# A change to a kernel

A Trainium2 kernel in raw Bass for eight cores. Each change is traced through the code before it is run; then its result is given, and at the end why.

## The inputs

From the reference program:

~~~python
D_MODEL = 1024
BATCH = 8
SEQ = 2048
DEPTH = 1
DEC_BATCH = 2
DEC_SEQ = 8192
GRID_W = 64
MIX_WIDTH = D_MODEL
ATT_WIDTH = MIX_WIDTH // 2
HEAD_DIM = 64
N_HEADS = ATT_WIDTH // HEAD_DIM
POOL_WIDTH = MIX_WIDTH - ATT_WIDTH
POOL_WINDOWS = (2, 4, 8, 16)
N_POOL = len(POOL_WINDOWS)
POOL_GROUP_DIM = POOL_WIDTH // N_POOL
IN_WIDTH = 3 * ATT_WIDTH + POOL_WIDTH
WIN_ROWS = 8
WIN_COLS = 16
D_FF = 2816
CONV_W = 3
EPS = 1e-6
def setup_inputs(seed: int = 0) -> dict:
    key = jax.random.key(seed)
    ks = jax.random.split(key, 24)
    nrm = jax.random.normal
    L, D, F = DEPTH, D_MODEL, D_FF
    f32 = jnp.float32
    conv_center = jnp.zeros((CONV_W, 1), f32).at[CONV_W // 2].set(1.0)
    return {
        "x_prompt": nrm(ks[0], (BATCH, SEQ, D), f32),
        "x_sample": nrm(ks[1], (DEC_BATCH, DEC_SEQ, D), f32),
        "c_prompt": nrm(ks[2], (BATCH, D), f32),
        "c_sample": nrm(ks[3], (DEC_BATCH, D), f32),
        "w_ada": nrm(ks[4], (L, D, 6 * D), f32) * (0.5 * D ** -0.5),
        "b_ada": nrm(ks[5], (L, 6 * D), f32) * 0.02,
        "norm1_g": 1.0 + 0.05 * nrm(ks[6], (L, D), f32),
        "norm2_g": 1.0 + 0.05 * nrm(ks[7], (L, D), f32),
        "w_in": nrm(ks[8], (L, D, IN_WIDTH), f32) * D ** -0.5,
        "q_norm_g": 1.0 + 0.05 * nrm(ks[9], (L, HEAD_DIM), f32),
        "k_norm_g": 1.0 + 0.05 * nrm(ks[10], (L, HEAD_DIM), f32),
        "rpb": 0.5 * nrm(ks[11], (L, N_HEADS, 2 * WIN_ROWS - 1, 2 * WIN_COLS - 1), f32),
        "w_pool": nrm(ks[12], (L, N_POOL, POOL_GROUP_DIM, POOL_GROUP_DIM), f32) * POOL_GROUP_DIM ** -0.5,
        "pool_scale": 1.0 + 0.1 * nrm(ks[13], (L, POOL_WIDTH), f32),
        "w_out": nrm(ks[14], (L, MIX_WIDTH, D), f32) * MIX_WIDTH ** -0.5,
        "w_up": nrm(ks[15], (L, D, 2 * F), f32) * D ** -0.5,
        "conv_w": conv_center[None] + 0.2 * nrm(ks[16], (L, CONV_W, 2 * F), f32),
        "conv_b": 0.02 * nrm(ks[17], (L, 2 * F), f32),
        "w_down": nrm(ks[18], (L, F, D), f32) * F ** -0.5,
    }
~~~

## The kernel

This version passes the check below. Parts that the changes do not touch are left out, as marked.

~~~python
import numpy as np
import ml_dtypes
from contextlib import ExitStack
import concourse.bass as bass
import concourse.mybir as mybir
from concourse.bass_utils import run_bass_kernel_spmd
F32 = mybir.dt.float32
BF16 = mybir.dt.bfloat16
AF = mybir.ActivationFunctionType
ALU = mybir.AluOpType
D = 1024
NKC = 8
NH = 8
HD = 64
FF = 2816
NJ = 22
# ... lines 17 to 19 left out
NEG = -30000.0
POOL_WINDOWS = (2, 4, 8, 16)
# ... lines 22 to 27 stand in the diff
DN_LAG = 13
# ... lines 29 to 44 stand in the diff
    if gk < 0 or gk >= seq_rows:
        return False
    rs = min(max(gq - 4, 0), seq_rows - 8)
# ... lines 48 to 114 stand in the diff
    M = np.zeros((4, 128, 128), np.float32)
    TS = seq_rows * 64
    src = {}
# ... lines 118 to 120 left out
    for gi, w in enumerate(POOL_WINDOWS):
        for i in range(8):
            for x in range(16):
# ... lines 124 to 127 left out
                hi = min(max(t - w // 2 + w, 0), TS)
# ... lines 129 to 131 left out
                if kind == 0:
                    M[gi, 16 * i + x, 16 * i + x] -= 1.0
    return M
# ... lines 135 to 141 stand in the diff
    return np.concatenate(mats, axis=0).transpose(1, 0, 2).astype(ml_dtypes.bfloat16)
def host_tables(core):
    ch = core % 4
# ... lines 145 to 154 left out
def static_tables():
    ident = np.eye(128, dtype=np.float32)
    bones = np.zeros((128, 128), np.float32)
    bones[:64, :64] = 1
# ... lines 159 to 172 stand in the diff
            q, k = (0, 320 if gi == 4 else 512, (row + 1) * 64), (0, 512, row + 5)
        for c in range(4):
            items.append((gi, 'q', c) + q)
            items.append((gi, 'k', c) + k)
        if part == 1 and gi == 0:
            items += [(gi, 'x', c, 1, 16, 0) for c in range(4)]
    return items
def uv_items(part):
# ... lines 181 to 190 stand in the diff
class Slot:
    def __init__(self):
        self.qk = self.uv = self.norm = self.pp = None
        self.tr = []
# ... lines 195 to 198 left out
    for gi in range(len(GROUPS[part])):
# ... lines 200 to 210 left out
    for p, (gi, tiles, k) in enumerate(prs):
# ... lines 212 to 225 left out
    for t, at in norms:
# ... lines 227 to 230 left out
        gi, ch = pi // 4, pi % 4
        at = base[gi] + 4 + 2 * ch if ch < 2 else base[gi + 1] + 2 * ch - 4
# ... lines 233 to 237 left out
QK = [qk_items(0), qk_items(1)]
UV = [uv_items(0), uv_items(1)]
HPAIRS = [hpairs(0), hpairs(1)]
INSLOTS = [in_slots(0), in_slots(1)]
def pool_sources(part, pi):
    gi, ch = pi // 4, pi % 4
    G = len(GROUPS[part])
    src = [(pi, 28 if gi == 0 and ch == 0 else (36 if gi == G - 1 and ch == 3 else 0))]
# ... lines 246 to 253 left out
    else:
        src.append((pi - 3, 40 if gi == G - 1 else 20))
        if gi < G - 1:
            src.append((pi + 1, 24))
# ... lines 258 to 269 stand in the diff
def last_of_group(items, gi):
    return max(n for n, it in enumerate(items) if it[0] <= gi) + 1 if gi >= 0 else 0
# ... lines 272 to 289 left out
def build_nc():
    nc = bass.Bass("TRN2", target_bir_lowering=False)
    def din(name, shape, dt=F32):
        return nc.dram_tensor(name, list(shape), dt, kind="ExternalInput").ap()
# ... lines 294 to 297 left out
    wada_d = din("w_ada", [D, 6 * D])
    bada_d = din("b_ada2", [2, 6 * D])
# ... lines 300 to 306 stand in the diff
    wout_d = din("w_out", [D, D])
    wup_d = din("w_up", [D, 2 * FF])
    convw_d = din("convw", [128, 44 * 3])
# ... lines 310 to 316 stand in the diff
    i2_d = din("i2", [2, 2])
    gate_d = [nc.dram_tensor("gate%d" % i, [2, D], F32, kind="Internal").ap() for i in range(2)]
# ... lines 319 to 326 left out
    with stack:
        def sb(name, shape, dt):
            return stack.enter_context(nc.sbuf_tensor("s_" + name, list(shape), dt))
        def sem(name):
            return stack.enter_context(nc.semaphore(name))
# ... lines 332 to 336 left out
        ng = sb("ng", [128, 16], F32)
        qkg = sb("qkg", [128, 2], F32)
# ... lines 339 to 342 left out
        hbias = sb("hbias", [128, 16], F32)
        modF = sb("modF", [128, 64], F32)
# ... lines 345 to 351 stand in the diff
            if len(shape) == 2:
                return v.rearrange("p (a b) -> p a b", a=shape[0])
# ... lines 354 to 356 left out
        def abf(off_kb, shape):
            o = int(off_kb * KB)
            return shaped(arena[:, o:o + int(np.prod(shape))], shape)
        def af32(off_kb, shape):
            o = int(off_kb * KB)
            return shaped(arena[:, o:o + 2 * int(np.prod(shape))].bitcast(F32), shape)
        def bank(i, n=512):
            return ps[:, i * 512:i * 512 + n]
        wada_sb = [abf(0, [8, 1024]), abf(16, [8, 1024])]
# ... lines 366 to 393 stand in the diff
        x1 = [af32(o, [1024]) for o in (170, 174, 178, 72, 76)]
        otmp = [af32(80 + 4 * i, [1024]) for i in range(2)]
# ... lines 396 to 398 left out
        G = abf(165.25, [GSLOTS, 256])
# ... lines 400 to 409 left out
        cw = convw[:, :].rearrange("p (c k) -> p c k", k=3)
# ... lines 411 to 419 stand in the diff
        l_const = sem("l_const")
# ... lines 421 to 446 left out
        a_uv = sem("a_uv")
        p_pool = sem("p_pool")
        d_mix = sem("d_mix")
# ... lines 450 to 457 stand in the diff
        a_hP = sem("a_hP")
# ... lines 459 to 461 left out
        d_hcat = sem("d_hcat")
        p_S = sem("p_S")
        d_bias = sem("d_bias")
        a_P = sem("a_P")
        p_PV = sem("p_PV")
        a_lnden = sem("a_lnden")
        a_rden = sem("a_rden")
        d_cat = sem("d_cat")
# ... lines 470 to 503 left out
        def pe_program():
# ... lines 505 to 527 left out
            for part in range(2):
# ... lines 529 to 569 left out
                for sl in slots:
# ... lines 571 to 574 left out
                    if sl.qk is not None:
# ... lines 576 to 580 left out
                        for kc in range(8):
# ... lines 582 to 584 left out
                            elif kind == 'x':
                                src = hT[:, kc, 3, off, :]
                            ins = pe.matmul(bank(2 + n % 2)[:, 0:N], lhsT=win[:, kc, wcol:wcol + 128],
                                            rhs=src, start=(kc == 0), stop=(kc == 7))
                        ins.then_inc(p_qk, 1)
                    if todo is not None:
                        pool_map(todo)
# ... lines 592 to 603 stand in the diff
                        transposes(t, p, j)
                    if sl.qk is not None:
                        n = sl.qk
                        N = QK[part][n][4]
                        pe.wait_ge(a_qksq, q0 + n + 1)
                        if n >= 1:
                            pe.wait_ge(a_ln, q0 + n)
# ... lines 611 to 617 left out
                for pi in tail:
# ... lines 619 to 627 stand in the diff
                        for w, (ch, row, q) in enumerate(((3, 0, 63), (0, 33, 33 * 64))):
                            at = 2 * (h // 2) + w
                            ins = pe.matmul(bank(4 + h % 2)[:, at:at + 1],
                                            lhsT=kT[hs, h // 2, ch, 16 * row:16 * row + 128],
                                            rhs=qT[hs, h // 2, q:q + 1], start=True, stop=True)
                        ins.then_inc(p_hS, 1)
                    pe.wait_ge(a_hP, 2)
                    for h in range(8):
                        for w, t in enumerate((20, 16)):
                            at = 8 * (h % 2) + 2 * (h // 2) + w
                            ins = pe.matmul(bank(0)[:, at:at + 1],
# ... lines 639 to 677 stand in the diff
                order = out_order(part)
                pe.wait_ge(l_wout, 128 * (part + 1))
                for n in range(NS[part] + 2):
                    if n < NS[part]:
                        s = order[n]
                        M = 128 if s < 16 else 2
# ... lines 684 to 694 left out
                    if m >= 0:
# ... lines 696 to 700 left out
                        M = 128 if order[m] < 16 else 2
# ... lines 702 to 740 left out
        def act_program():
# ... lines 742 to 745 left out
            for part in range(2):
# ... lines 747 to 770 left out
                for sl in slots:
                    if sl.qk is not None:
                        n = sl.qk
                        N = QK[part][n][4]
                        act.wait_ge(p_qk, q0 + n + 1)
                        if n >= 2:
                            act.wait_ge(p_ss, q0 + n - 1)
                        act.activation(out=sq[n % 2][:, 0:N], in_=bank(2 + n % 2)[:, 0:N],
                                       func=AF.Square).then_inc(a_qksq, 1)
                    if sl.norm is not None:
# ... lines 781 to 787 stand in the diff
                                    if max(x for x, _ in pool_sources(part, pi)) < t
# ... lines 789 to 798 stand in the diff
                        n = sl.qk
                        N = QK[part][n][4]
                        act.wait_ge(p_ss, q0 + n + 1)
                        if n >= 2:
                            act.wait_ge(d_qk, q0 + n - 1)
                        act.activation(out=rs[n % 2][:, 0:N], in_=bank(4)[:, 0:N], func=AF.Ln,
                                       scale=1.0 / HD, bias=epsb[:, 1:2]).then_inc(a_ln, 1)
                    if sl.norm is not None:
                        row_rstd(sl.norm)
                    if sl.qk is not None:
                        act.wait_ge(a_ln, q0 + n + 1)
# ... lines 810 to 818 stand in the diff
                        act.activation(out=hPT[:, 8 * s:8 * s + 8], in_=bank(4 + s)[:, 0:8],
                                       func=AF.Exp).then_inc(a_hP, 1)
# ... lines 821 to 823 left out
                    act.activation(out=rh[0:64, :, 0, :], in_=Oh[64:128, :, 0, :], func=AF.Ln).then_inc(a_hln, 1)
                    act.activation(out=rh[64:128, :, 1, :], in_=Oh[0:64, :, 1, :], func=AF.Ln).then_inc(a_hln, 1)
                    act.wait_ge(a_hln, 2)
                    act.activation(out=rh[0:64, :, 0, :], in_=rh[0:64, :, 0, :], func=AF.Exp,
# ... lines 828 to 858 stand in the diff
                    k = 8 + n % 8
                    sc = stat[:, k * 2:k * 2 + 1]
                    sr = stat[:, k * 2 + 1:k * 2 + 2]
                    M = 128 if out_order(part)[n] < 16 else 2
# ... lines 863 to 897 left out
        def dve_program():
# ... lines 899 to 921 left out
            for part in range(2):
# ... lines 923 to 928 left out
                def modulate(p):
# ... lines 930 to 940 left out
                    ins.then_inc(d_hT, 1)
                def scale_qk(n):
                    _, kind, c, off, N, at = QK[part][n]
                    which = 0 if kind == 'q' else 1
                    dve.wait_ge(a_rs, q0 + n + 1)
                    src, scl = bank(2 + n % 2)[:, 0:N], rs[n % 2][:, 0:N]
# ... lines 947 to 953 stand in the diff
                        dst = kT[:, c, 3, 0:16]
                    dve.scalar_tensor_tensor(out=dst, in0=src, scalar=qkg[:, which:which + 1], in1=scl, op0=ALU.mult,
                                             op1=ALU.mult).then_inc(d_qk, 1)
# ... lines 957 to 977 left out
                for sl in slots + [Slot()]:
# ... lines 979 to 986 left out
                    last = sl
                for pi in tail:
# ... lines 989 to 997 stand in the diff
                        dve.tensor_tensor(out=bank(4 + s)[:, 0:8], in0=bank(4 + s)[:, 0:8], in1=hbias[:, 8 * s:8 * s + 8],
                                          op=ALU.add).then_inc(d_hbias, 1)
# ... lines 1000 to 1002 left out
                    for s in range(2):
# ... lines 1004 to 1034 stand in the diff
                if part == 0:
                    dve.memset(h2T[:, :, 0:1], 0.0)
                    dve.memset(h2T[:, :, 2049:2050], 0.0)
                dve.wait_ge(l_g1, 16 * (part + 1))
                for n in range(NS[part] + 3):
                    if n < NS[part]:
# ... lines 1041 to 1044 left out
                        M = 128 if out_order(part)[n] < 16 else 2
# ... lines 1046 to 1103 left out
        def pool_program():
# ... lines 1105 to 1116 left out
            def load_up(j):
                pool.dma_start(out=wup_u[j][:, :, 0:128],
                               in_=wup_v[:, :, j * 128:(j + 1) * 128]).then_inc(l_wup[j], 16)
                pool.dma_start(out=wup_u[j][:, :, 128:256],
                               in_=wup_v[:, :, FF + j * 128:FF + (j + 1) * 128]).then_inc(l_wup[j], 16)
            for part in range(2):
                n0 = before(NT, part)
                pre, slots, tail = INSLOTS[part]
                pool.dma_start(out=wpool, in_=wpool_v).then_inc(l_wpool, 16)
                def normalise(t):
                    pool.wait_ge(a_rstd, n0 + t + 1)
                    pool.tensor_scalar(out=xn1[t % 4], in0=xt[t % 4], scalar1=stat[:, (t % 8) * 2 + 1:(t % 8) * 2 + 2],
# ... lines 1129 to 1157 stand in the diff
                    load_up(j)
                for n in range(NS[part]):
                    M = 128 if out_order(part)[n] < 16 else 2
                    pool.wait_ge(d_otmp, o0 + n + 1)
                    pool.wait_ge(l_x1[n % 5], 16 * (x1_use[part][n % 5] + n // 5 + 1))
                    pool.tensor_tensor(out=x1[n % 5][0:M, :], in0=x1[n % 5][0:M, :], in1=otmp[n % 2][0:M, :],
                                       op=ALU.add).then_inc(g_x1, 1)
# ... lines 1165 to 1193 left out
        def sp_program():
# ... lines 1195 to 1208 left out
            sp.wait_ge(d_modrow, 6)
            sp.dma_start(out=gate_d[1], in_=modrow[5][0:2, :]).then_inc(st_gate, 16)
            sp.wait_ge(st_gate, 32)
            stage_barrier(sp, 1)
            for part in range(2):
                n0 = before(NT, part)
# ... lines 1215 to 1239 stand in the diff
                               if s < 16 and m % 5 == slot and (p < part or m <= n))
                def load_x(n):
                    s = order[n]
# ... lines 1243 to 1250 stand in the diff
                stage_barrier(sp, 3 + 4 * part)
                for n in range(3, 5):
                    load_x(n)
                for n in range(NS[part]):
                    if order[n] < 16:
                        s = order[n]
                        sp.wait_ge(g_x1, o0 + n + 1)
                        sp.dma_start(out=x1_d[part][s * 128:(s + 1) * 128, :], in_=x1[n % 5]).then_inc(st_x1[n % 5], 16)
# ... lines 1259 to 1289 left out
def kernel(x_prompt, x_sample, c_prompt, c_sample, w_ada, b_ada, norm1_g, norm2_g,
           w_in, q_norm_g, k_norm_g, rpb, w_pool, pool_scale, w_out, w_up,
           conv_w, conv_b, w_down):
    f32 = np.float32
# ... lines 1294 to 1300 stand in the diff
    fm = lambda v: np.ascontiguousarray(A(v).reshape(-1, 128).T)
    ngv = np.concatenate([fm(A(norm1_g)[0]), fm(A(norm2_g)[0])], axis=1)
    qkg = np.stack([np.tile(A(q_norm_g)[0], 2), np.tile(A(k_norm_g)[0], 2)], axis=1)
    pscale = fm(A(pool_scale)[0])
    cw = A(conv_w)[0]
    convw = np.ascontiguousarray(cw.reshape(3, 44, 128).transpose(2, 1, 0)).reshape(128, 132)
# ... lines 1307 to 1313 stand in the diff
    for core in range(N_CORES):
        sb_, ch = core // 4, core % 4
        R0 = 32 * ch
# ... lines 1317 to 1330 left out
        m.update(xp=x_prompt[core], xs=xs.reshape(22 * 128, D), cT=np.ascontiguousarray(cT))
# ... lines 1332 to 1339 left out
~~~

## The check

Each version is built for the chip and then run in the instruction-level simulator with its race detector on. The run must end, and the outputs must be finite and agree with the reference within bounds. A version can fail by a data race, a semaphore race, a deadlock, NaN or inf, wrong values, a read of memory that it has not written, or a refusal by the build. The simulator fills memory that was never written with NaN and refuses most reads of bytes that still belong to an earlier tile.

## Change 1, to the kernel above

~~~diff
--- before.py
+++ after.py
@@ -22,6 +22,7 @@
 N_CORES = 8
 TROW0 = [0, -6]
 NT = [16, 21]
+NV = 21
 NS = [16, 17]
 FG = 8
 FUNITS = FG * NJ
@@ -29,16 +30,20 @@
 GSLOTS = 24
 SEQ_ROWS = [32, 128]
 KROWS = 41
-KR0 = [0, -5]
-QR0 = [0, -1]
+KR0 = -5
+QR0 = -1
 NQC = 34 * 64
 CHUNK_Q = [(0, 24), (8, 40), (24, 56), (40, 64)]
 CHUNK_TAB = [0, 24, 24, 56]
 TABW = 80
-SREAD = 4
-PVLAG = 3
-NORMLAG = 5
+NSB = 5
+NOB = 3
+PVLAG = 4
+NORMLAG = 6
 PTN = 8
+NTAB = 4
+NBH = 32
+NUNIT = 4 * NBH
 def row_valid(seq_rows, R0, qr_local, kr_local):
     gq = R0 + qr_local
     gk = R0 + kr_local
@@ -48,67 +53,48 @@
     return rs <= gk <= rs + 7
 def part_R0(part, core):
     return 0 if part == 0 else 32 * (core % 4)
-def key_tiles(part):
-    if part == 0:
-        return [dict(kr0=0, lo=0, hi=12, segs=[(0, 4, 15), (4, 8, 7)], special=[(15 + i, i) for i in range(4)]),
-                dict(kr0=8, lo=5, hi=20, segs=[(5, 15, 0)], special=[]),
-                dict(kr0=16, lo=13, hi=28, segs=[(13, 15, 0)], special=[]),
-                dict(kr0=24, lo=21, hi=32, segs=[(21, 8, 0), (29, 3, 19)], special=[(19 + i, 29 + i) for i in range(3)])]
-    return [dict(kr0=-4, lo=0, hi=8, segs=[(0, 4, 15), (4, 4, 11)], special=[(15 + i, i) for i in range(4)]),
-            dict(kr0=4, lo=0, hi=16, segs=[(0, 4, 19), (4, 12, 3)], special=[(19 + i, i) for i in range(4)]),
-            dict(kr0=12, lo=9, hi=24, segs=[(9, 15, 0)], special=[]),
-            dict(kr0=20, lo=17, hi=32, segs=[(17, 12, 0), (29, 3, 23)], special=[(23 + i, 29 + i) for i in range(3)]),
-            dict(kr0=28, lo=25, hi=32, segs=[(25, 4, 0), (29, 3, 26)], special=[(26 + i, 29 + i) for i in range(3)])]
-KT = [key_tiles(0), key_tiles(1)]
-TABR = [22, 29]
-NTL = [4 * len(KT[0]), 4 * len(KT[1])]
-def closing(part):
-    out = {}
-    for b in range(4):
-        last = max(T for T, kt in enumerate(KT[part]) if kt['lo'] < 8 * b + 8 and kt['hi'] > 8 * b)
-        out.setdefault(4 * last + 3, []).append(b)
-    return out
-CLOSING = [closing(0), closing(1)]
-def pv_pieces(part, T):
-    kt = KT[part][T]
-    cuts = sorted({kt['lo'], kt['hi']} | {r for r in (8, 16, 24) if kt['lo'] < r < kt['hi']})
-    return list(zip(cuts[:-1], cuts[1:]))
-def first_of_block(part, b):
-    return min(T for T, kt in enumerate(KT[part]) if kt['lo'] < 8 * b + 8 and kt['hi'] > 8 * b)
-def tab_rows(part):
-    rows = [(d, None) for d in range(-3, 12)] + [None] * (TABR[part] - 15)
-    for kt in KT[part]:
-        for tr, r in kt['special']:
-            rows[tr] = (r - kt['kr0'], (r, kt['kr0']))
-    return rows
+def table_rows(b):
+    near = [(4 + j, (b == 0 and j < 4) or (b == 3 and j > 4)) for j in range(8)]
+    far = [(j - 4, (b == 0 and j < 4) or (b == 3 and j > 4)) for j in range(0 if b == 0 else 1, 8)]
+    return near, far
+def far_first(b):
+    return 0 if b == 0 else 1
+TABR = 16
+VARIANT = [0, 1, 1, 2]
+VBLOCK = [0, 1, 3]
 def tab_mask(part, core):
     cols = np.arange(GRID_W)
     cs = np.clip(cols - WIN_COLS // 2, 0, GRID_W - WIN_COLS)
-    m = np.zeros((128, TABR[part], TABW), np.float32)
+    m = np.zeros((128, 3, TABR, TABW), np.float32)
     R0 = part_R0(part, core)
-    for tr, (d, sp) in enumerate(tab_rows(part)):
-        for i in range(8):
-            ok = (-4 <= i - d <= 3) if sp is None else row_valid(SEQ_ROWS[part], R0, sp[0], sp[1] + i)
-            if not ok:
-                m[16 * i:16 * i + 16, tr, :] = NEG
+    for v, b in enumerate(VBLOCK):
+        near, far = table_rows(b)
+        for k, (d, special) in enumerate(near + far):
+            kr0 = 8 * b - 4 if k < 8 else 8 * b + 4
+            for i in range(8):
+                ok = row_valid(SEQ_ROWS[part], R0, kr0 + d, kr0 + i) if special else -4 <= i - d <= 3
+                if not ok:
+                    m[16 * i:16 * i + 16, v, k, :] = NEG
     for ch in (0, 1, 3):
         q0, q1 = CHUNK_Q[ch]
         for x in range(16):
             kc = 16 * ch + x
             bad = ~((cs[q0:q1] <= kc) & (kc < cs[q0:q1] + WIN_COLS))
-            m[x::16, :, CHUNK_TAB[ch]:CHUNK_TAB[ch] + q1 - q0][:, :, bad] = NEG
-    return m.reshape(128, TABR[part] * TABW).astype(ml_dtypes.bfloat16)
-def tab_index(part):
-    dr = np.zeros((128, TABR[part], TABW), np.int64)
-    dc = np.zeros((128, TABR[part], TABW), np.int64)
+            m[x::16, :, :, CHUNK_TAB[ch]:CHUNK_TAB[ch] + q1 - q0][..., bad] = NEG
+    return m.astype(ml_dtypes.bfloat16)
+def tab_index():
+    dr = np.zeros((3, 128, TABR, TABW), np.int64)
+    dc = np.zeros((3, 128, TABR, TABW), np.int64)
     i = (np.arange(128) // 16)[:, None, None]
     x = (np.arange(128) % 16)[:, None, None]
-    d = np.array([r[0] for r in tab_rows(part)])[None, :, None]
-    dr[:] = np.clip(i - d + 7, 0, 14)
+    for v, b in enumerate(VBLOCK):
+        near, far = table_rows(b)
+        d = np.array([r[0] for r in near + far])
+        dr[v, :, :len(d), :] = np.clip(i - d[None, :, None] + 7, 0, 14)
     for ch in (0, 1, 3):
         q0, q1 = CHUNK_Q[ch]
-        dc[:, :, CHUNK_TAB[ch]:CHUNK_TAB[ch] + q1 - q0] = np.clip(16 * ch + x - np.arange(q0, q1)[None, None, :] + 15, 0, 30)
-    return dr.reshape(128, -1), dc.reshape(128, -1)
+        dc[:, :, :, CHUNK_TAB[ch]:CHUNK_TAB[ch] + q1 - q0] = np.clip(16 * ch + x - np.arange(q0, q1)[None, None, :] + 15, 0, 30)
+    return dr.reshape(3, 128, -1), dc.reshape(3, 128, -1)
 POOL_SRC = [(0, 0), (0, -1), (0, 1), (0, 3), (-8, 3), (0, -3), (8, -3)]
 def pool_matrix(row0, ch, seq_rows, kind):
     drow, dch = POOL_SRC[kind]
@@ -135,7 +121,7 @@
 def pool_matrices(part, core):
     R0 = part_R0(part, core)
     rows = SEQ_ROWS[part]
-    first, last = (0, 24) if part == 0 else (R0 - 4, R0 + 28)
+    first, last = R0 - 4, R0 + 28
     mats = [pool_matrix(4096, 1 if k < 3 else (0 if k < 5 else 3), 8192, k) for k in range(7)]
     mats += [pool_matrix(first, 0, rows, 0), pool_matrix(first, 0, rows, 3),
              pool_matrix(last, 3, rows, 0), pool_matrix(last, 3, rows, 5)]
@@ -159,14 +145,14 @@
     bones[64:, 64:] = 1
     return dict(ident=ident.astype(ml_dtypes.bfloat16), bones=bones.astype(ml_dtypes.bfloat16),
                 i2=np.eye(2, dtype=np.float32))
-GROUPS = [[[0, 1, 2, 3], [4, 5, 6, 7], [8, 9, 10, 11], [12, 13, 14, 15]],
+GROUPS = [[[0, 1], [2, 3, 4, 5], [6, 7, 8, 9], [10, 11, 12, 13], [14, 15]],
           [[0, 1, 2, 3, 4], [5, 6, 7, 8], [9, 10, 11, 12], [13, 14, 15, 16], [17, 18, 19, 20]]]
 def qk_items(part):
     items = []
     for gi, tiles in enumerate(GROUPS[part]):
         row = TROW0[part] + 2 * tiles[0]
         if part == 0:
-            q, k = (0, 512, row * 64), (0, 512, row)
+            q, k = (0, 128 * len(tiles), (row + 1) * 64), (0, 128 * len(tiles), row + 5)
         elif gi == 0:
             q, k = (5, 320, 0), (2, 512, 1)
         else:
@@ -181,10 +167,12 @@
     items = []
     for gi, tiles in enumerate(GROUPS[part]):
         r0 = 2 if part == 1 and gi == 0 else 0
-        items += [(gi, 'u', 4 * gi + ch, ch, r0) for ch in range(4)]
-        items += [(gi, 'v', 4 * gi + ch, ch, r0) for ch in range(4)]
+        nr = min(8, 2 * len(tiles))
+        p0 = 64 if part == 0 and gi == 0 else 0
+        items += [(gi, 'u', 4 * gi + ch, ch, r0, nr, p0) for ch in range(4)]
+        items += [(gi, 'v', 4 * gi + ch, ch, r0, nr, p0) for ch in range(4)]
         if part == 1 and gi == 0:
-            items.append((gi, 'v', 20, 3, 1))
+            items.append((gi, 'v', 20, 3, 1, 8, 0))
     return items
 def hpairs(part):
     return [(gi, tiles[k:k + 2], k) for gi, tiles in enumerate(GROUPS[part]) for k in range(0, len(tiles), 2)]
@@ -258,12 +246,10 @@
     return src
 def pool_kept(part, pi):
     gi, ch = pi // 4, pi % 4
-    if part == 0:
-        return 0, 8, 512 * gi + 16 * ch, None
     if gi == 0:
-        return 4, 8, 16 * ch, ((3, 15, 2048) if ch == 3 else None)
+        return 4, 8, 16 * ch, ((3, 15, 2048) if part == 1 and ch == 3 else None)
     if gi == 4:
-        return 0, 4, 1792 + 16 * ch, ((4, 0, 2049) if ch == 0 else None)
+        return 0, 4, 1792 + 16 * ch, ((4, 0, 2049) if part == 1 and ch == 0 else None)
     return 0, 8, 256 + 512 * (gi - 1) + 16 * ch, None
 def uv_index(part, kind, t):
     return next(n for n, it in enumerate(UV[part]) if it[1] == kind and it[2] == t)
@@ -300,7 +286,7 @@
     ng_d = din("ng", [128, 16])
     win_d = din("w_in", [D, 2048])
     qkg_d = din("qkg", [128, 2])
-    rpbT_d = [din("rpbT%d" % p, [NH, 128, TABR[p] * TABW]) for p in range(2)]
+    rpbT_d = din("rpbT", [NH, 3, 128, TABR * TABW])
     rpbH_d = din("rpbH", [128, 16])
     wpool_d = din("w_pool", [4, 128, 128])
     pscale_d = din("pscale", [128, 4])
@@ -310,7 +296,7 @@
     convb_d = din("convb", [128, 44])
     wdn_d = din("w_down", [FF, D])
     mpool_d = din("mpool", [2, 128, 44, 128], BF16)
-    tmask_d = [din("tmask%d" % p, [128, TABR[p] * TABW], BF16) for p in range(2)]
+    tmask_d = [din("tmask%d" % p, [128, 3, TABR, TABW], BF16) for p in range(2)]
     halov_d = din("halov", [128, 2])
     ident_d = din("ident", [128, 128], BF16)
     bones_d = din("bones", [128, 128], BF16)
@@ -345,7 +331,7 @@
         amod = sb("amod", [128, 32], F32)
         stat = sb("stat", [128, 64], F32)
         epsb = sb("epsb", [128, 2], F32)
-        arena = sb("arena", [128, 103680], BF16)
+        arena = sb("arena", [128, 105216], BF16)
         ps = stack.enter_context(nc.psum_tensor("ps", [128, 4096], F32))
         KB = 512
         def shaped(v, shape):
@@ -366,28 +352,28 @@
         modrow = [af32(132.25 + 4 * i, [1024]) for i in range(6)]
         brow = [af32(156.25 + 4 * i, [1024]) for i in range(6)]
         psF = bank(6, 64)
-        vaug = abf(0, [21, 4, 192])
+        vaug = abf(0, [NV, 4, 192])
         win = abf(32, [8, 2048])
         xt = [af32(64 + 4 * i, [1024]) for i in range(4)]
         xn1 = [abf(80 + 2 * i, [1024]) for i in range(4)]
         hTg = [abf(88, [8, 640]), abf(98, [8, 512])]
         ur = [abf(122.25 + i, [512]) for i in range(9)]
         mixT = abf(131.25, [4, 128])
-        sq = [abf(199.5 + i, [512]) for i in range(2)]
-        wpool = abf(201.5, [4, 128])
+        sq = [abf(202.5 + i, [512]) for i in range(2)]
+        wpool = abf(204.5, [4, 128])
         catA = abf(88, [4, 2050])
         catP = abf(106, [4, 2050])
         qT = abf(132.25, [4, NQC])
         kT = abf(149.25, [4, 4, KROWS * 16])
-        tab = [af32(o, [max(TABR), TABW]) for o in (170, 64, 73.5)]
-        tmask = abf(179.5, [max(TABR), TABW])
-        mpool = abf(184.5, [44, 128])
-        rs = [af32(195.5 + 2 * i, [512]) for i in range(2)]
+        tab = [af32(o, [TABR, TABW]) for o in (170, 175, 64, 69)]
+        tmask = abf(180, [3, TABR, TABW])
+        mpool = abf(187.5, [44, 128])
+        rs = [af32(198.5 + 2 * i, [512]) for i in range(2)]
         PT = [abf(122.25 + i, [512]) for i in range(PTN)]
         rd = [af32(83 + 2 * i, [512]) for i in range(2)]
         hPT = abf(130.25, [16])
         hrd = af32(130.5, [16])
-        wout = abf(186.5, [8, 1024])
+        wout = abf(187.5, [8, 1024])
         wup_u = [abf(32 + 4 * j if j < 8 else (4 * (j - 8) if j < 16 else 4 * j), [8, 256]) for j in range(NJ)]
         wdn_u = [abf(88 + 2 * j, [1024]) for j in range(NJ)]
         h2T = abf(132.25, [8, 2050])
@@ -411,9 +397,7 @@
         psT = ps[:, 0:1024].bitcast(BF16).rearrange("p (k t) -> p k t", k=8)
         def hbuf(part, gi):
             w = hTg[gi % 2]
-            n = 8
-            if gi == 0:
-                n = 2 * len(GROUPS[part][0])
+            n = 2 * len(GROUPS[part][gi])
             return w[:, :, 0:64 * n].rearrange("p k (h r x) -> p k h r x", h=4, x=16)
         def pT2(k):
             return ps[:, (4 + 2 * k) * 512:(6 + 2 * k) * 512].bitcast(BF16).rearrange("p (k t) -> p k t", k=8)
@@ -450,8 +434,9 @@
         p_wp = sem("p_wp")
         d_pcat = sem("d_pcat")
         g_ones = sem("g_ones")
+        g_pad = sem("g_pad")
         l_tmask = sem("l_tmask")
-        l_tab = [sem("l_tab%d" % i) for i in range(3)]
+        l_tab = [sem("l_tab%d" % i) for i in range(NTAB)]
         g_tab = sem("g_tab")
         p_hS = sem("p_hS")
         d_hbias = sem("d_hbias")
@@ -592,12 +577,12 @@
                         todo = None
                     if sl.uv is not None:
                         m = sl.uv
-                        _, kind, t, ch, r0 = UV[part][m]
+                        _, kind, t, ch, r0, nr, _ = UV[part][m]
                         col0 = 1536 if kind == 'u' else 1024
                         if m >= 2:
                             pe.wait_ge(a_uv, u0 + m - 1)
                         for kc in range(8):
-                            ins = pe.matmul(bank(5 + m % 2), lhsT=hT[:, kc, ch, r0:r0 + 8, :],
+                            ins = pe.matmul(bank(5 + m % 2)[0:16 * nr, :], lhsT=hT[:, kc, ch, r0:r0 + nr, :],
                                             rhs=win[:, kc, col0:col0 + 512], start=(kc == 0), stop=(kc == 7))
                         ins.then_inc(p_uv, 1)
                     for t, p, j in sl.tr:
@@ -619,9 +604,8 @@
                     pool_mix(pi)
                     pool_map(pi)
                 stage_barrier(pe, 2 + 4 * part)
-                s0 = 8 * NTL[0] * part
-                c0_ = 32 * part
-                NTP = NTL[part]
+                s0 = NUNIT * part
+                c0_ = NBH * part
                 if part == 1:
                     for h in range(8):
                         hs = slice(64 * (h % 2), 64 * (h % 2) + 64)
@@ -639,39 +623,41 @@
                                             lhsT=vaug[:, t, h // 2, 64 * (h % 2):64 * (h % 2) + 128],
                                             rhs=hPT[:, at:at + 1], start=True, stop=True)
                     ins.then_inc(p_hPV, 1)
-                for u in range(8 * NTP + PVLAG):
-                    if u < 8 * NTP:
-                        h, T, ch = u // NTP, u % NTP // 4, u % 4
-                        kt = KT[part][T]
+                for u in range(NUNIT + PVLAG):
+                    if u < NUNIT:
+                        b, h, ch = u // 32, u // 4 % 8, u % 4
                         hs = slice(64 * (h % 2), 64 * (h % 2) + 64)
                         q0, q1 = CHUNK_Q[ch]
-                        r0 = kt['kr0'] - KR0[part]
-                        n = (kt['hi'] - kt['lo']) * (q1 - q0)
-                        qv = qT[hs, h // 2, (kt['lo'] - QR0[part]) * 64:(kt['hi'] - QR0[part]) * 64]
-                        if u >= 4:
-                            pe.wait_ge(a_P, s0 + u - 3)
-                        pe.matmul(bank(4 + u % 4)[:, 0:n], lhsT=kT[hs, h // 2, ch, 16 * r0:16 * r0 + 128],
-                                  rhs=qv.rearrange("p (r x) -> p r x", x=64)[:, :, q0:q1], start=True,
-                                  stop=True).then_inc(p_S, 1)
+                        w = q1 - q0
+                        if u >= NSB:
+                            pe.wait_ge(a_P, s0 + u - NSB + 1)
+                        Sb = bank(NOB + u % NSB)
+                        qv = qT[hs, h // 2, 64 * (8 * b + 1):64 * (8 * b + 9)].rearrange("p (r x) -> p r x", x=64)
+                        j0 = far_first(b)
+                        pe.matmul(Sb[:, 0:8 * w], lhsT=kT[hs, h // 2, ch, 16 * (8 * b + 1):16 * (8 * b + 9)],
+                                  rhs=qv[:, :, q0:q1], start=True, stop=True)
+                        pe.matmul(Sb[:, 8 * w:(16 - j0) * w], lhsT=kT[hs, h // 2, ch, 16 * (8 * b + 9):16 * (8 * b + 17)],
+                                  rhs=qv[:, j0:8, q0:q1], start=True, stop=True).then_inc(p_S, 1)
                     v = u - PVLAG
                     if v >= 0:
-                        h, T, ch = v // NTP, v % NTP // 4, v % 4
+                        b, h, ch = v // 32, v // 4 % 8, v % 4
                         q0, q1 = CHUNK_Q[ch]
-                        lo = KT[part][T]['lo']
+                        w = q1 - q0
+                        j0 = far_first(b)
+                        bh = v // 4
+                        if ch == 0 and bh >= NOB:
+                            pe.wait_ge(d_cat, c0_ + bh - NOB + 1)
+                        elif ch == 0 and part == 1:
+                            pe.wait_ge(d_hcat, 2)
                         pe.wait_ge(a_P, s0 + v + 1)
-                        for ra, rb in pv_pieces(part, T):
-                            b = ra // 8
-                            first = T == first_of_block(part, b) and ch == 0
-                            if first and h > 0:
-                                pe.wait_ge(d_cat, c0_ + 4 * (h - 1) + b + 1)
-                            elif first and part == 1:
-                                pe.wait_ge(d_hcat, 2)
-                            O = bank(b).rearrange("p (r x) -> p r x", x=64)
-                            ins = pe.matmul(O[:, ra - 8 * b:rb - 8 * b, q0:q1],
-                                            lhsT=vaug[:, 4 * T + ch, h // 2, 64 * (h % 2):64 * (h % 2) + 128],
-                                            rhs=PT[v % PTN][:, (ra - lo) * (q1 - q0):(rb - lo) * (q1 - q0)],
-                                            start=first, stop=False, skip_group_check=True)
-                        ins.then_inc(p_PV, 1)
+                        O = bank(bh % NOB).rearrange("p (r x) -> p r x", x=64)
+                        vs = slice(64 * (h % 2), 64 * (h % 2) + 128)
+                        P = PT[v % PTN]
+                        pe.matmul(O[:, :, q0:q1], lhsT=vaug[:, 4 * b + ch, h // 2, vs], rhs=P[:, 0:8 * w],
+                                  start=(ch == 0), stop=False, skip_group_check=True)
+                        pe.matmul(O[:, j0:8, q0:q1], lhsT=vaug[:, 4 * b + 4 + ch, h // 2, vs],
+                                  rhs=P[:, 8 * w:(16 - j0) * w], start=False, stop=(ch == 3),
+                                  skip_group_check=True).then_inc(p_PV, 1)
                 stage_barrier(pe, 3 + 4 * part)
                 o0 = before(NS, part)
                 r0_ = before(NPAIR, part)
@@ -781,7 +767,9 @@
                         row_sum(sl.norm)
                     if sl.uv is not None:
                         m = sl.uv
-                        _, kind, t, _, _ = UV[part][m]
+                        _, kind, t, _, _, nr, p0 = UV[part][m]
+                        ub = bank(5 + m % 2)[0:16 * nr, :]
+                        us = slice(p0, p0 + 16 * nr)
                         act.wait_ge(p_uv, u0 + m + 1)
                         if kind == 'u':
                             done = [pi for pi in range(4 * len(GROUPS[part]))
@@ -789,10 +777,10 @@
                                     and min(x for x, _ in pool_sources(part, pi)) <= t - 9]
                             if done:
                                 act.wait_ge(p_pool, m0 + done[-1] + 1)
-                            act.copy(out=ur[t % 9], in_=bank(5 + m % 2)).then_inc(a_uv, 1)
+                            act.copy(out=ur[t % 9][us, :], in_=ub).then_inc(a_uv, 1)
                         else:
-                            act.copy(out=vaug[:, t, :, :].rearrange("p c (s d) -> p c s d", s=3)[:, :, 0:3:2, :],
-                                     in_=bank(5 + m % 2).rearrange("p (c s d) -> p c s d", c=4, s=2)).then_inc(a_uv, 1)
+                            act.copy(out=vaug[us, t, :, :].rearrange("p c (s d) -> p c s d", s=3)[:, :, 0:3:2, :],
+                                     in_=ub.rearrange("p (c s d) -> p c s d", c=4, s=2)).then_inc(a_uv, 1)
                     if sl.norm is not None:
                         row_ln(sl.norm)
                     if sl.qk is not None:
@@ -810,9 +798,8 @@
                         act.activation(out=rs[n % 2][:, 0:N], in_=rs[n % 2][:, 0:N], func=AF.Exp,
                                        scale=-0.5).then_inc(a_rs, 1)
                 stage_barrier(act, 2 + 4 * part)
-                s0 = 8 * NTL[0] * part
-                c0_ = 32 * part
-                NTP = NTL[part]
+                s0 = NUNIT * part
+                c0_ = NBH * part
                 if part == 1:
                     act.wait_ge(d_hbias, 2)
                     for s in range(2):
@@ -828,31 +815,29 @@
                                    scale=-1.0).then_inc(a_hrd, 1)
                     act.activation(out=rh[64:128, :, 1, :], in_=rh[64:128, :, 1, :], func=AF.Exp,
                                    scale=-1.0).then_inc(a_hrd, 1)
-                for u in range(8 * NTP + NORMLAG):
-                    if u < 8 * NTP:
-                        h, T, ch = u // NTP, u % NTP // 4, u % 4
-                        kt = KT[part][T]
-                        q0, q1 = CHUNK_Q[ch]
-                        n = (kt['hi'] - kt['lo']) * (q1 - q0)
+                for u in range(NUNIT + NORMLAG):
+                    if u < NUNIT:
+                        n = (16 - far_first(u // 32)) * (CHUNK_Q[u % 4][1] - CHUNK_Q[u % 4][0])
                         act.wait_ge(d_bias, s0 + u + 1)
                         if u >= PTN:
                             act.wait_ge(p_PV, s0 + u - PTN + 1)
-                        act.activation(out=PT[u % PTN][:, 0:n], in_=bank(4 + u % 4)[:, 0:n],
+                        act.activation(out=PT[u % PTN][:, 0:n], in_=bank(NOB + u % NSB)[:, 0:n],
                                        func=AF.Exp).then_inc(a_P, 1)
                     v = u - NORMLAG
-                    if v >= 0:
-                        h = v // NTP
-                        vh = slice(64 * (h % 2), 64 * (h % 2) + 64)
-                        dh = slice(64 - 64 * (h % 2), 128 - 64 * (h % 2))
-                        for blk in CLOSING[part].get(v % NTP, []):
-                            k = c0_ + 4 * h + blk
-                            act.wait_ge(p_PV, s0 + v + 1)
-                            if 4 * h + blk >= 2:
-                                act.wait_ge(d_cat, k - 1)
-                            act.activation(out=rd[k % 2][vh, :], in_=bank(blk)[dh, :], func=AF.Ln).then_inc(a_lnden, 1)
-                            act.wait_ge(a_lnden, k + 1)
-                            act.activation(out=rd[k % 2][vh, :], in_=rd[k % 2][vh, :], func=AF.Exp,
-                                           scale=-1.0).then_inc(a_rden, 1)
+                    if v >= 0 and v % 4 == 3:
+                        bh = v // 4
+                        h = bh % 8
+                        pr = c0_ // 2 + bh // 2
+                        rdp = rd[pr % 2]
+                        act.wait_ge(p_PV, s0 + v + 1)
+                        if bh >= 4:
+                            act.wait_ge(d_cat, c0_ + bh // 2 * 2 - 2)
+                        act.activation(out=rdp[64 * (h % 2):64 * (h % 2) + 64, :],
+                                       in_=bank(bh % NOB)[64 - 64 * (h % 2):128 - 64 * (h % 2), :],
+                                       func=AF.Ln).then_inc(a_lnden, 1)
+                        if h % 2 == 1:
+                            act.wait_ge(a_lnden, c0_ + bh + 1)
+                            act.activation(out=rdp, in_=rdp, func=AF.Exp, scale=-1.0).then_inc(a_rden, 1)
                 stage_barrier(act, 3 + 4 * part)
                 o0 = before(NS, part)
                 for n in range(NS[part]):
@@ -947,7 +932,9 @@
                     if kind == 'q':
                         dst = qT[:, c, at:at + N]
                     elif kind == 'k':
-                        dst = kT[:, c, :, 16 * at:16 * at + 128]
+                        if part == 0:
+                            dve.wait_ge(g_pad, 1)
+                        dst = kT[:, c, :, 16 * at:16 * at + N // 4]
                         src = src.rearrange("p (h x) -> p h x", h=4)
                         scl = scl.rearrange("p (h x) -> p h x", h=4)
                     else:
@@ -989,9 +976,8 @@
                     keep_mix(pi)
                     keep_pool(pi)
                 stage_barrier(dve, 2 + 4 * part)
-                s0 = 8 * NTL[0] * part
-                c0_ = 32 * part
-                NTP = NTL[part]
+                s0 = NUNIT * part
+                c0_ = NBH * part
                 if part == 1:
                     dve.wait_ge(p_hS, 8)
                     for s in range(2):
@@ -1004,31 +990,29 @@
                         vh = slice(64 * s, 64 * s + 64)
                         dve.tensor_tensor(out=catA[vh, :, 2048:2050], in0=Oh[vh, :, s, :], in1=rh[vh, :, s, :],
                                           op=ALU.mult).then_inc(d_hcat, 1)
-                for u in range(8 * NTP + NORMLAG + 1):
-                    if u < 8 * NTP:
-                        h, T, ch = u // NTP, u % NTP // 4, u % 4
-                        kt = KT[part][T]
+                for u in range(NUNIT + NORMLAG + 1):
+                    if u < NUNIT:
+                        bh, ch = u // 4, u % 4
                         q0, q1 = CHUNK_Q[ch]
                         w = q1 - q0
-                        t0 = CHUNK_TAB[ch]
-                        if u % NTP == 0:
-                            dve.wait_ge(g_tab, 8 * part + h + 1)
+                        nr = 16 - far_first(u // 32)
+                        if ch == 0:
+                            dve.wait_ge(g_tab, c0_ + bh + 1)
                         dve.wait_ge(p_S, s0 + u + 1)
-                        for r, nr, tr in kt['segs']:
-                            a = (r - kt['lo']) * w
-                            Sv = bank(4 + u % 4)[:, a:a + nr * w].rearrange("p (r x) -> p r x", x=w)
-                            ins = dve.tensor_tensor(out=Sv, in0=Sv, in1=tab[h % 3][:, tr:tr + nr, t0:t0 + w],
-                                                    op=ALU.add)
-                        ins.then_inc(d_bias, 1)
+                        Sv = bank(NOB + u % NSB)[:, 0:nr * w].rearrange("p (r x) -> p r x", x=w)
+                        dve.tensor_tensor(out=Sv, in0=Sv,
+                                          in1=tab[bh % NTAB][:, 0:nr, CHUNK_TAB[ch]:CHUNK_TAB[ch] + w],
+                                          op=ALU.add).then_inc(d_bias, 1)
                     v = u - NORMLAG - 1
-                    if v >= 0:
-                        h = v // NTP
-                        vh = slice(64 * (h % 2), 64 * (h % 2) + 64)
-                        for blk in CLOSING[part].get(v % NTP, []):
-                            k = c0_ + 4 * h + blk
-                            dve.wait_ge(a_rden, k + 1)
-                            dve.tensor_tensor(out=catA[vh, h // 2, 512 * blk:512 * blk + 512], in0=bank(blk)[vh, :],
-                                              in1=rd[k % 2][vh, :], op=ALU.mult).then_inc(d_cat, 1)
+                    if v >= 0 and v % 8 == 7:
+                        pr = v // 8
+                        dve.wait_ge(a_rden, c0_ // 2 + pr + 1)
+                        for s in range(2):
+                            bh = 2 * pr + s
+                            blk, h = bh // 8, bh % 8
+                            vh = slice(64 * s, 64 * s + 64)
+                            dve.tensor_tensor(out=catA[vh, h // 2, 512 * blk:512 * blk + 512], in0=bank(bh % NOB)[vh, :],
+                                              in1=rd[(c0_ // 2 + pr) % 2][vh, :], op=ALU.mult).then_inc(d_cat, 1)
                 stage_barrier(dve, 3 + 4 * part)
                 o0 = before(NS, part)
                 r0_ = before(NPAIR, part)
@@ -1129,29 +1113,38 @@
                                        scalar2=None, op0=ALU.mult).then_inc(g_xn, 1)
                 for t in pre.norms[0:2]:
                     normalise(t)
+                if part == 0:
+                    kp = kT.rearrange("p c h (r x) -> p (c h) r x", x=16)
+                    pool.memset(kp[:, :, 0:5, :], 0.0)
+                    pool.memset(kp[:, :, 37:41, :], 0.0).then_inc(g_pad, 1)
+                    for t in range(4):
+                        pool.memset(ur[t][0:64, :], 0.0)
+                    pool.memset(vaug[0:64, 0:4, :, :], 0.0).then_inc(g_pad, 1)
+                    pool.wait_ge(g_pad, 2)
+                    pool.memset(vaug[64:128, 16:20, :, :], 0.0).then_inc(g_pad, 1)
+                    pool.wait_ge(g_pad, 3)
                 pool.memset(vaug[:, :, :, 64:128], 1.0).then_inc(g_ones, 1)
                 for t in pre.norms[2:]:
                     normalise(t)
                 for sl in slots:
                     if sl.norm is not None:
                         normalise(sl.norm)
-                R = TABR[part]
-                def bias_table(h):
-                    if h == 0:
+                def bias_table(bh):
+                    if bh == 0:
                         pool.wait_ge(l_tmask, 16 * (part + 1))
-                    pool.wait_ge(l_tab[h % 3], 16 * ((3, 3, 2)[h % 3] * part + h // 3 + 1))
-                    pool.tensor_tensor(out=tab[h % 3][:, 0:R, :], in0=tab[h % 3][:, 0:R, :], in1=tmask[:, 0:R, :],
+                    pool.wait_ge(l_tab[bh % NTAB], 16 * (8 * part + bh // NTAB + 1))
+                    tb = tab[bh % NTAB]
+                    pool.tensor_tensor(out=tb, in0=tb, in1=tmask[:, VARIANT[bh // 8], :, :],
                                        op=ALU.add).then_inc(g_tab, 1)
                 bias_table(0)
+                bias_table(1)
                 stage_barrier(pool, 2 + 4 * part)
-                bias_table(1)
                 for kc in range(8):
                     pool.dma_start(out=wout[:, kc, :], in_=wout_v[:, kc, :]).then_inc(l_wout, 16)
-                for h in range(2, 8):
-                    bias_table(h)
-                    if h < 6:
-                        load_up(2 * h - 4)
-                        load_up(2 * h - 3)
+                for bh in range(2, NBH):
+                    bias_table(bh)
+                    if bh % 2 == 0 and bh < 18:
+                        load_up(bh // 2 - 1)
                 stage_barrier(pool, 3 + 4 * part)
                 o0 = before(NS, part)
                 for j in range(8, 18):
@@ -1215,25 +1208,26 @@
                 b = part
                 o0 = before(NS, part)
                 order = out_order(part)
-                s0 = 8 * NTL[0] * part
+                s0 = NUNIT * part
                 sp.dma_start(out=mpool, in_=mpool_d[part]).then_inc(l_mpool, 16)
-                sp.dma_start(out=tmask[:, 0:TABR[part], :],
-                             in_=tmask_d[part].rearrange("p (r x) -> p r x", x=TABW)).then_inc(l_tmask, 16)
-                def load_tab(h):
-                    sp.dma_start(out=tab[h % 3][:, 0:TABR[part], :],
-                                 in_=rpbT_d[part][h].rearrange("p (r x) -> p r x", x=TABW)).then_inc(l_tab[h % 3], 16)
+                sp.dma_start(out=tmask, in_=tmask_d[part]).then_inc(l_tmask, 16)
+                def load_tab(bh):
+                    src = rpbT_d[bh % 8][VARIANT[bh // 8]]
+                    sp.dma_start(out=tab[bh % NTAB],
+                                 in_=src.rearrange("p (r x) -> p r x", x=TABW)).then_inc(l_tab[bh % NTAB], 16)
                 for t in range(4, NT[part]):
                     sp.wait_ge(g_xn, n0 + t - 3)
                     load_xt(part, t)
                     if t == 8:
                         load_tab(0)
+                        load_tab(1)
                 sp.wait_ge(g_xn, n0 + NT[part])
-                load_tab(1)
+                load_tab(2)
+                load_tab(3)
                 stage_barrier(sp, 2 + 4 * part)
-                load_tab(2)
-                for h in range(3, 8):
-                    sp.wait_ge(d_bias, s0 + NTL[part] * (h - 2))
-                    load_tab(h)
+                for bh in range(4, NBH):
+                    sp.wait_ge(d_bias, s0 + 4 * (bh - 3))
+                    load_tab(bh)
                 def stx(part, n, slot=None):
                     slot = n % 5 if slot is None else slot
                     return sum(1 for p in range(part + 1) for m, s in enumerate(out_order(p))
@@ -1243,8 +1237,8 @@
                     r0 = 128 * s + 384 * part if s < 16 else 21 * 128 + 63
                     M = 128 if s < 16 else 2
                     sp.dma_start(out=x1[n % 5][0:M, :], in_=xin[part][r0:r0 + M, :]).then_inc(l_x1[n % 5], 16)
-                sp.wait_ge(d_bias, s0 + 7 * NTL[part])
-                sp.wait_ge(g_tab, 8 * (part + 1))
+                sp.wait_ge(d_bias, s0 + 120)
+                sp.wait_ge(g_tab, NBH * (part + 1))
                 sp.dma_start(out=g1row, in_=gate_d[0][b:b + 1, :].partition_broadcast(128)).then_inc(l_g1, 16)
                 for n in range(3):
                     load_x(n)
@@ -1294,7 +1288,7 @@
     A = lambda a: np.ascontiguousarray(np.asarray(a, dtype=f32))
     x_prompt, x_sample = A(x_prompt), A(x_sample)
     st = static_tables()
-    rpbT = [np.ascontiguousarray(A(rpb)[0][(slice(None),) + tab_index(p)]) for p in range(2)]
+    rpbT = np.ascontiguousarray(A(rpb)[0][(slice(None),) + tab_index()])
     key = np.arange(128)
     rpbH = np.stack([A(rpb)[0][:, 3 + key // 16, key % 16], A(rpb)[0][:, 3 + key // 16, 15 + key % 16]], axis=2)
     rpbH = np.ascontiguousarray(rpbH.reshape(4, 2, 128, 2).transpose(2, 1, 0, 3)).reshape(128, 16)
@@ -1307,7 +1301,7 @@
     convb = fm(A(conv_b)[0])
     shared = dict(
         w_ada=A(w_ada)[0], b_ada2=np.ascontiguousarray(np.broadcast_to(A(b_ada)[0][None, :], (2, 6 * D))),
-        ng=ngv, w_in=A(w_in)[0], qkg=np.ascontiguousarray(qkg), rpbT0=rpbT[0], rpbT1=rpbT[1], rpbH=rpbH,
+        ng=ngv, w_in=A(w_in)[0], qkg=np.ascontiguousarray(qkg), rpbT=rpbT, rpbH=rpbH,
         w_pool=A(w_pool)[0], pscale=pscale, w_out=A(w_out)[0], w_up=A(w_up)[0],
         convw=convw, convb=convb, w_down=A(w_down)[0], ident=st['ident'], bones=st['bones'], i2=st['i2'])
     in_maps = []
~~~

### Trace

1. The diff in order.
- Constants: NV=21, KR0=-5, QR0=-1, NSB=5, NOB=3, PVLAG=4, NORMLAG=6, NTAB=4, NBH=32, NUNIT=128.
- Tables: `table_rows`, `tab_mask`, `tab_index` give 3 variants of 16 rows by 80. Part 0 pool matrices use R0-4 and R0+28.
- Part 0 groups become 2,4,4,4,2 tiles; UV items gain `nr` and `p0`; `pool_kept` follows part 1's layout.
- Inputs `rpbT` and `tmask` change shape; the arena grows to 105216, with sq, wpool, tab, tmask, mpool, rs and wout moved.
- PE, ACT and DVE attention loops: block, head, chunk order, two key tiles per unit, S in banks 3..7, O in banks 0..2, normalisation by head pairs.
- Pool: pad memsets with `g_pad`, and one table per (block, head). SP: table loads over 4 slots.

2. Space. The arena is 105216·2 = 210432 B, 205.5 KiB. The SBUF page of the Trainium skill gives about 208 KiB usable, leaving about 2400 B. Printed small tensors are ng 64, qkg 8, hbias 64, modF 256, amod 128, stat 256, epsb 8: 784 B. Inputs imply ident 256, bones 256, convw 528, convb 176, pscale 16, halov 8, i2 8: 1248 B more, 2032 B. About 370 B remain for cT copies and padding. The hidden declarations decide, but the visible total fits.

3. Overlaps. tab is 5 KiB: 170–175, 175–180, 64–69, 69–74. tmask is 7.5 KiB, 180–187.5; mpool 11 KiB to 198.5; rs to 202.5; sq to 204.5; wpool to 205.5. kT ends at 169.75. tab[2] and tab[3] lie on xt; SP loads them after `sp.wait_ge(g_xn, n0 + NT[part])`. wout 187.5–203.5 covers mpool, rs and sq, but is loaded after barrier 2. x1[0..2] at 170–182 cover tab[0], tab[1] and tmask: d_bias 120 finishes bh 0..29 (bh 28 and 29 are the last in slots 0 and 1), and g_tab 32 finishes the tmask reads. x1[3] at 72 overlays tab[3] but follows barrier 3.

4. Are the masks right? Near keys are rows 8b-4..8b+3, far 8b+4..8b+11. For b=1, j=0 the window is 4..11, exactly near, so j0=1 loses nothing. For b=0, j=0..3 the clamped window 0..7 needs far, and j0=0. For b=3, j=5..7, rows 24..31 lie across both tiles and are marked special. Index `i - d + 7` is key minus query plus 7. Row 15 of variants 1 and 2 is never read since nr=15. The shapes [8,3,128,1280] and [128,3,16,80] match the declarations.

5. Are the part 0 pads written before reads? kT row r is local row r-5: data fills r=5..36, and memsets cover 0:5 and 37:41. For gi 0, N=256 gives N//4=64 columns at 80; for a middle group 128. PE reads at most 16·41=656, the row length. v tiles 0..3 have 64:128 from ACT and 0:64 from memset; tiles 16..19 the reverse. The ones memset follows `pool.wait_ge(g_pad, 3)`, and ACT writes other columns. PE reads both after barrier 2. Initialisation closes.

6. ur[0..3][0:64] are zeroed on Pool without a direct PE wait. Can PE's pooling read them first? The memsets precede `for t in pre.norms[2:]`, so any g_xn count above 2 follows them on each Pool core. pi 0 runs at `base[gi] + 4`, and PE must transpose group 1's tiles 2..5 around there. The exact slot is in left-out lines, so this stays a modest risk. Later, t=16 writes ur[7][0:64]; its other half holds finite older data.

7. S banks. Unit 0 uses bank 3, unit 4 bank 7, unit 5 bank 3 after a_P 1. Widths: ch 1, b=0 gives 16·32=512, one bank exactly; ch 0, b=1 gives 15·24=360. The second `start=True` clears bits, not the first matmul's data, per the PSUM page of the Trainium skill. The increment sits on the second matmul, and TensorE completes in program order. DVE waits p_S, ACT waits d_bias.

8. O banks. Only ch 0's near matmul starts; bits of other columns are then clear, so chunk 1 (columns 8..39) adds in 8..23 and overwrites 24..39. All 64 columns are covered by chunk 3. bh 3 reuses bank 0 after d_cat 1, bh 4 bank 1 after d_cat 2, bh 31 bank 1 after d_cat 29. The halo result in bank 0 is protected by d_hcat 2; halo scores in banks 4 and 5 are finished by a_hP 2.

9. Does pair normalisation deadlock with only three banks? bh 5 starts at PE trip 24 and needs d_cat 3, from pair 1. ACT handles bh 3 at trip 21 after p_PV 16, made at PE trip 19. DVE closes pair 1 at trip 22, needing p_S 23 from PE trip 22, before trip 24. In general bh odd starts at trip 4bh+4 and DVE closes at 4bh+2. The last trips reach v=127 on PE (131), ACT (133) and DVE (134). No cycle.

10. rd counts. bh 4 rewrites rd[0] after d_cat 2, when pair 0 has been read. The joint Exp waits a_lnden bh+1, and DVE waits a_rden 16·part+pr+1, one increment per pair. ACT's Ln of bh 2 reads bank 2 while DVE reads banks 0 and 1, so no bank collision.

11. Tables. Slot bh%4 gets 8 loads per part, matching `8 * part + bh // NTAB + 1`. bh 4 loads after d_bias 4, bh 31 after 112, meaning bh 27 finished. Pool's tables 0 and 1 before barrier 2 need loads issued at t==8, which come earlier. load_up runs j=0..7 for even bh 2..16.

12. Remaining unknowns: left-out slot code must take 7-element UV items and 4-row k items; printed users (`uv_index`, `last_of_group`) index safely. Arithmetic, banks and semaphores all agree. The riskiest new access is the PE read of the ur pads, ordered through later g_xn counts after the Pool memsets. The forecast is a pass, with tight SBUF space second.

Verdict before the run: it passes the check (chance of passing: 77 in 100).

### Result

The version passed the check. It also gave the right result on a Trainium2 chip.

## Why change 1 passed

A near version failed with a data race:

~~~text
RaceCondition: Serialization hazard (Pool instruction with Q7 core 4 writing SBUF partitions 64-79 then Pool instruction with Q7 core 0 writing SBUF partitions 64-79): the earlier instruction is Pool instruction #65 and engine Pool is only synchronized with Pool instructions through #60 when the current instruction issues; two Q7 cores both reading, or both writing, the same 16 SBUF partitions at the same time can corrupt data and hang the Pool engine (seen on trn2 hardware). Make the Pool engine wait for the earlier instruction's completion before it issues the current one.
Earlier instruction:
[cut]
~~~

From that version to this one:

~~~diff
--- before.py
+++ after.py
@@ -1121,4 +1121,5 @@
                         pool.memset(ur[t][0:64, :], 0.0)
                     pool.memset(vaug[0:64, 0:4, :, :], 0.0).then_inc(g_pad, 1)
+                    pool.wait_ge(g_pad, 2)
                     pool.memset(vaug[64:128, 16:20, :, :], 0.0).then_inc(g_pad, 1)
                     pool.wait_ge(g_pad, 3)
~~~

The most fragile place is Pool's pad block in part 0. The operand of `pool.memset(vaug[64:128, 16:20, :, :], 0.0)` starts at partition 64, so Q7 core 0 serves partitions 64-79. The `kp` memsets in front of it start at partition 0, so core 4 serves those partitions there. The four `ur` memsets and `vaug[0:64, 0:4, :, :]` stop at partition 63.

The GPSIMD page of the Trainium skill supports it: consecutive Pool instructions are no barrier between Q7 cores.

The near version lacks only `pool.wait_ge(g_pad, 2)`, and its message reports core 4, then core 0, writing partitions 64-79. As printed here, with its end cut, it names Pool #65 and no source line. The earlier instruction is likely a `kp` memset, most likely the one with `.then_inc(g_pad, 1)`. The current one is the `vaug[64:128, 16:20]` memset: the added wait stands directly in front of it, and `pool.wait_ge(g_pad, 3)` already holds the Pool instructions after it in both versions.

In the passing kernel a count of 2 needs the second `kp` memset and the `vaug[0:64]` memset both complete. Each core runs its shares in order, so earlier full-width Pool work is finished too. `pool.wait_ge(g_pad, 3)` protects the return to start partition 0 for the ones memset.

The trace in hindsight. The forecast was right, but the trace did not name the place most easily broken. Step 5 quoted `pool.wait_ge(g_pad, 3)` and used it for initialisation; no step asked which Q7 core serves partitions 64-79 when the start partition changes, or mentioned the wait on 2. Steps 7 to 10 did carry the pass on banks and semaphores, and their numbers recount correctly. One sentence of step 4 is false: row 15 of variants 1 and 2 is read, because `bias_table` on Pool adds all 16 rows of `tb` and of `tmask[:, VARIANT[bh // 8], :, :]`. Only DVE stops at 15 rows. The row is loaded from the host tables, so this does no harm.

Step 2 (hidden declarations), step 6 (transpose slots) and step 12 (item unpacking) rested on left-out lines. The pass settles that the build found space and that the detector saw no race on the `ur` pads. The chip run gave the right result.

To carry over. When a change adds Pool instructions whose operands start at different partitions, map each core from each operand's own start, and check for a completion wait wherever two cores meet on the same 16 partitions.
